# A change to a kernel

A Trainium2 kernel in raw Bass. Each change is traced through the code before it is run; then its result is given, and at the end why.

## The inputs

From the reference program:

~~~python
D_MODEL = 1024
BATCH = 1
SEQ = 512
DEPTH = 2
CHUNK = 64
N_META = 16
N_A_LAYERS = DEPTH // 2
N_B_LAYERS = DEPTH - N_A_LAYERS
S5_GROUP = 16
S5_GROUPS = D_MODEL // S5_GROUP
S5_STATE = 64
S5_MIN_STEP = 1e-3
S5_MAX_STEP = 1e-1
N_HEADS = 16
N_KV_HEADS = 4
HEAD_DIM = 64
GQ = N_HEADS // N_KV_HEADS
WINDOW = 128
WINDOW_CHUNKS = WINDOW // CHUNK
FFN_DIM = 2816
CONV_WIDTH = 3
RMS_EPS = 1e-6
NEG_INF = -1e30
kernel_name = 'yoco_s5_swa_sink_convffn_meta'
_drawn_inputs = setup_inputs
def setup_inputs(seed: int = 0) -> dict:
    key = jax.random.key(seed)
    ks = jax.random.split(key, 24)
    nrm = jax.random.normal
    f32 = jnp.float32
    D, F, G, P, Hc = D_MODEL, FFN_DIM, S5_GROUPS, S5_STATE, S5_GROUP
    qd, kvd = N_HEADS * HEAD_DIM, 2 * N_KV_HEADS * HEAD_DIM
    n_idx = jnp.arange(P, dtype=f32)
    return {
        'x': nrm(ks[0], (BATCH, SEQ, D), f32),
        'meta': nrm(ks[1], (N_META, D), f32),
        's5_norm': 1.0 + 0.02 * nrm(ks[2], (N_A_LAYERS, D), f32),
        's5_lambda_re': -0.5 + 0.01 * nrm(ks[3], (N_A_LAYERS, G, P), f32),
        's5_lambda_im': math.pi * n_idx + 0.01 * nrm(ks[4], (N_A_LAYERS, G, P), f32),
        's5_log_step': jax.random.uniform(ks[5], (N_A_LAYERS, G), f32, math.log(S5_MIN_STEP), math.log(S5_MAX_STEP)),
        's5_b_re': nrm(ks[6], (N_A_LAYERS, G, P, Hc), f32) * (2 * Hc) ** -0.5,
        's5_b_im': nrm(ks[7], (N_A_LAYERS, G, P, Hc), f32) * (2 * Hc) ** -0.5,
        's5_c_re': nrm(ks[8], (N_A_LAYERS, G, Hc, P), f32) * (2 * P) ** -0.5,
        's5_c_im': nrm(ks[9], (N_A_LAYERS, G, Hc, P), f32) * (2 * P) ** -0.5,
        's5_d': nrm(ks[10], (N_A_LAYERS, D), f32),
        's5_w_glu': nrm(ks[11], (N_A_LAYERS, D, 2 * D), f32) * D ** -0.5,
        'kv_norm': 1.0 + 0.02 * nrm(ks[12], (D,), f32),
        'w_kv': nrm(ks[13], (D, kvd), f32) * D ** -0.5,
        'attn_norm': 1.0 + 0.02 * nrm(ks[14], (N_B_LAYERS, D), f32),
        'w_q': nrm(ks[15], (N_B_LAYERS, D, qd), f32) * D ** -0.5,
        'sinks': 0.5 * nrm(ks[16], (N_B_LAYERS, N_HEADS), f32),
        'w_o': nrm(ks[17], (N_B_LAYERS, qd, D), f32) * qd ** -0.5,
        'ffn_norm': 1.0 + 0.02 * nrm(ks[18], (DEPTH, D), f32),
        'ffn_w_up': nrm(ks[19], (DEPTH, D, 2 * F), f32) * D ** -0.5,
        'ffn_conv': nrm(ks[20], (DEPTH, CONV_WIDTH, 2 * F), f32) * CONV_WIDTH ** -0.5,
        'ffn_w_down': nrm(ks[21], (DEPTH, F, D), f32) * F ** -0.5,
        'final_norm': 1.0 + 0.02 * nrm(ks[22], (D,), f32),
    }
def setup_inputs(seed=0):
    import zlib
    import numpy as np
    out = dict(_drawn_inputs(seed))
    spreads = {}
    factors = {'s5_norm': 5.671,
     's5_lambda_re': 8.0,
     's5_b_re': 2.898,
     's5_b_im': 2.92,
     's5_c_re': 2.888,
     's5_c_im': 2.876,
     'kv_norm': 8.0,
     'attn_norm': 8.0,
     'sinks': 4.288,
     'ffn_norm': 2.784,
     'final_norm': 2.825}
    for name, (base, spread) in spreads.items():
        noise = np.random.default_rng([zlib.crc32(name.encode()), seed]).standard_normal(out[name].shape)
        drawn = base * np.exp(spread * noise) if base else spread * noise
        out[name] = __import__('jax').numpy.asarray(drawn.astype(out[name].dtype))
    for name, factor in factors.items():
        out[name] = (out[name] * factor).astype(out[name].dtype)
    return out
~~~

## The kernel

This version passes the check below. Parts that the changes do not touch are left out, as marked.

~~~python
from contextlib import ExitStack
import numpy as np
import concourse.bass as bass
from concourse import mybir
F32 = mybir.dt.float32
F32R = mybir.dt.float32r
I32 = mybir.dt.int32
ACT = mybir.ActivationFunctionType
ALU = mybir.AluOpType
AX = mybir.AxisListType
P = 128
D = 1024
SEQ = 512
META = 16
L = SEQ + META
HALF = L // 2
KD = D // P
FFN = 2816
KF = FFN // P
EPS = 1e-6
G, S, HC = 64, 64, 16
# ... lines 22 to 27 stand in the diff
NQ = NCH + 1
BAND = 2 * CH
KEYS = BAND + META
HD = 64
HEADS = 16
# ... lines 33 to 48 left out
class Chain:
    def __init__(self, eng, sem):
        self.eng, self.sem, self.base, self.moving, self.k = eng, sem, 0, None, 0
    def did(self, ins):
        self.k += 1
        ins.then_inc(self.sem, 1)
        return self.value()
# ... lines 56 to 60 left out
    def sync(self):
        self.eng.wait_ge(self.sem, self.value())
    def link(self, ins):
        self.did(ins)
        self.sync()
# ... lines 66 to 71 left out
def trunk(nc, x, meta, s5_norm, s5_lambda_re, s5_lambda_im, s5_log_step, s5_b_re, s5_b_im, s5_c_re, s5_c_im,
# ... lines 73 to 78 left out
    def at(name, col, cols, dtype=F32):
        assert first + col + cols <= last, name
        return nc.alloc_sbuf_tensor_at(name, [P, cols], dtype, offset=4 * (first + col))
# ... lines 82 to 84 left out
        def put(self, name, cols, dtype=F32):
            assert self.col + cols <= self.end, (name, self.col + cols - self.end)
            t = at(name, self.col, cols, dtype)
            self.col += (cols + 7) // 8 * 8
            return t
    W_RAW, W_SPL = 2 * KS * P, 4 * KS * P
    Z_K = 0
    Z_H = Z_K + 616
    Z_RAW = Z_H + KD * L
    Z_SPL = Z_RAW + W_RAW
    Z_A = Z_SPL + W_SPL
    Z_B = Z_A + 2 * KD * L
    Z_C = Z_B + 2 * KF * L
    C_COLS = last - first - Z_C
    z = Zone(Z_K, Z_H - Z_K)
    ident = z.put("ident", P)
# ... lines 101 to 111 left out
    raw = at("raw", Z_RAW, W_RAW)[:].rearrange("p (b c) -> p b c", b=2)
    zs = Zone(Z_SPL, W_SPL)
    w_hi = zs.put("w_hi", W_SPL // 2, F32R)[:].rearrange("p (b c) -> p b c", b=2)
    w_lo = zs.put("w_lo", W_SPL // 2, F32R)[:].rearrange("p (b c) -> p b c", b=2)
    tiles = lambda t, n: t[:].rearrange("p (k n) -> p k n", k=n)
    za = Zone(Z_A, 2 * KD * L)
    xa_hi = tiles(za.put("xa_hi", KD * L, F32R), KD)
    xa_lo = tiles(za.put("xa_lo", KD * L, F32R), KD)
    zb = Zone(Z_B, 2 * KF * L)
    act_hi = tiles(zb.put("act_hi", KF * L, F32R), KF)
    act_lo = tiles(zb.put("act_lo", KF * L, F32R), KF)
    f32 = lambda ap: ap.bitcast(F32)
    def tile_of(t, m, a=0, b=L):
        return t[:, m, a:b] if isinstance(m, int) else t[:, bass.ds(m, 1), a:b].rearrange("p a n -> p (a n)")
    def column(t, m):
        return t[:, m:m + 1] if isinstance(m, int) else t[:, bass.ds(m, 1)]
# ... lines 128 to 134 stand in the diff
            for r in range(2)]
# ... lines 136 to 157 stand in the diff
    pi = zp.put("pm_int", P, I32)
    lst = zp.put("lst", 2)
    stp = zp.put("stp", 2)
    se = {n: zp.put("se_" + n, 2) for n in ("a", "b", "c", "d")}
    sei = zp.put("se_int", 2, I32)
    g5row = zp.put("g5row", TH)
# ... lines 164 to 167 left out
    win_t = zh.put("win_t", 2 * 2 * 4 * TH)[:].rearrange("p (b r q t h) -> p b r q t h", b=2, r=2, q=4, t=T)
    win = zh.put("win", 2 * 2 * 4 * P)[:].rearrange("p (b r q s) -> p b r q s", b=2, r=2, q=4)
    zr = Zone(Z_RAW, W_RAW)
    bbar = [zr.put(f"bbar{r}", PAIRS * HC)[:].rearrange("p (q h) -> p q h", q=PAIRS) for r in range(2)]
# ... lines 172 to 177 stand in the diff
    zs = Zone(Z_SPL, W_SPL)
    kern = zs.put("kern", 2 * 8 * TH)[:].rearrange("p (b q c) -> p b q c", b=2, q=8)
    zs = Zone(Z_SPL + 4 * TH * 7, W_SPL - 4 * TH * 7)
    bpad = [zs.put(f"bpad{r}", PAIRS * 2 * HC)[:].rearrange("p (q g h) -> p q g h", q=PAIRS, g=2) for r in range(2)]
    zc = Zone(Z_C, C_COLS)
    rinv = zc.put("rinv", L)
# ... lines 184 to 192 left out
    zc = Zone(Z_C + 3 * L + 2 * L, 2 * (L + 2) + 2 * L + L)
# ... lines 194 to 198 left out
    zb = Zone(Z_B, 2 * KF * L)
# ... lines 200 to 205 left out
    za = Zone(Z_A, 2 * KD * L)
# ... lines 207 to 213 left out
    za = Zone(Z_A, 2 * KD * L)
# ... lines 215 to 222 left out
    with ctx:
        sem = lambda name: ctx.enter_context(nc.semaphore(name))
# ... lines 225 to 227 left out
        raw_landed = [sem("raw_landed0"), sem("raw_landed1")]
        hi_done, lo_done, slab_used = sem("hi_done"), sem("lo_done"), sem("slab_used")
        act_chain, dve_chain, pool_chain = sem("act_chain"), sem("dve_chain"), sem("pool_chain")
        consts_set, x_in, par_in, rows_in, b_in, c_in, g5_in, d_in, xt_in = (
            sem(n) for n in ("consts_set", "x_in", "par_in", "rows_in", "b_in", "c_in", "g5_in", "d_in", "xt_in"))
        angles_ready, sincos_ready, par_ready, ssq5_ready, rst5_ready, xn_ready = (
            sem(n) for n in ("angles_ready", "sincos_ready", "par_ready", "ssq5_ready", "rst5_ready", "xn_ready"))
        s5_full = sem("s5_full")
# ... lines 236 to 242 stand in the diff
        glu_x_hi = sem("glu_x_hi")
        glu_sig, glu_mul, ubuf_zero = sem("glu_sig"), sem("glu_mul"), sem("ubuf_zero")
        RES = ("glu", "dn0", "o", "dn1")
        h_done, sq_done, acc_zero, acc_done, x_hi_done, x_lo_done = (
            {p: sem(f"{n}_{p}") for p in RES} for n in ("h_done", "sq_done", "acc_zero", "acc_done", "x_hi_done",
                                                        "x_lo_done"))
        stat_full, stat_read, rinv_ready = (
            {p: sem(f"{n}_{p}") for p in ("glu", "dn0", "o")} for n in ("stat_full", "stat_read", "rinv_ready"))
        UPS = ("up0", "up1")
        up_evicted, tap_done, conv_gate, silu_done, act_done, act_hi_done, act_lo_done = (
            {p: sem(f"{n}_{p}") for p in UPS} for n in ("up_evicted", "tap_done", "conv_gate", "silu_done", "act_done",
                                                        "act_hi_done", "act_lo_done"))
        dint_set, dist_abs, dist_set, pads_zero = (sem(n) for n in ("dint_set", "dist_abs", "dist_set", "pads_zero"))
        kv_evicted, v_full, v_copied, kv_written, k_in, v_in = (
            sem(n) for n in ("kv_evicted", "v_full", "v_copied", "kv_written", "k_in", "v_in"))
        xq_hi_done, xq_lo_done, q_evicted, scores_done, m_ready, exp_done, rden_ready, p_ready = (
            sem(n) for n in ("xq_hi_done", "xq_lo_done", "q_evicted", "scores_done", "m_ready", "exp_done",
                             "rden_ready", "p_ready"))
        pt_full, pt_copied, pv_done, ao_hi_done, ao_lo_done = (
            sem(n) for n in ("pt_full", "pt_copied", "pv_done", "ao_hi_done", "ao_lo_done"))
        hg_done, ot_full, ot_copied, fin_full, fin_rms, fin_rinv, scaled_act, scaled_dve, written = (
# ... lines 264 to 273 stand in the diff
        def full_wait(eng, name):
            eng.wait_ge(s5_full, fill_of[name] + 1)
        def copied_wait(eng, name):
            n = fill_of[name]
            eng.wait_ge(s5_free[n % 4], n // 4 + 1)
        def frees(ins, name):
            ins.then_inc(s5_free[fill_of[name] % 4], 1)
        @block.sync
        def _(sp):
            dma = sp.dma_start
            dma(pm["lr"][0:PAIRS, :], s5_lambda_re[0].rearrange("(q t) s -> q (t s)", t=2)).then_inc(par_in, 16)
            dma(pm["li"][0:PAIRS, :], s5_lambda_im[0].rearrange("(q t) s -> q (t s)", t=2)).then_inc(par_in, 16)
            dma(lst[0:PAIRS, :], s5_log_step[0].rearrange("(q t) -> q t", t=2)).then_inc(par_in, 16)
            dma(xc[0:2, :], meta.rearrange("(c t) d -> c (t d)", t=T)).then_inc(x_in, 16)
            dma(xc[2:NC, :], x[0].rearrange("(c t) d -> c (t d)", t=T)).then_inc(x_in, 16)
            for t in range(T):
                dma(g5row[0:G, t * HC:(t + 1) * HC], s5_norm[0].rearrange("(g h) -> g h", g=G)).then_inc(g5_in, 16)
            for n, g in enumerate((ffn_norm[0], kv_norm, attn_norm[0], ffn_norm[1], final_norm)):
                dma(grow[n * KD:(n + 1) * KD, :], g.rearrange("(k p) -> k p", p=P)).then_inc(rows_in, 16)
# ... lines 293 to 295 left out
            dma(sinkrow[:, :], sinks[0].partition_broadcast(P)).then_inc(rows_in, 16)
            for r, b in enumerate((s5_b_re, s5_b_im)):
                dma(braw[r], b[0].rearrange("(q t) s h -> (t s) q h", t=2)).then_inc(b_in, 16)
            for r, c in enumerate((s5_c_re, s5_c_im)):
                for t in range(2):
                    dma(craw[r][:, :, t, :],
                        c[0].rearrange("g h s -> (g h) s").rearrange("(r q) s -> q r s", r=KD)).then_inc(c_in, 16)
# ... lines 303 to 312 stand in the diff
                for t in range(T):
                    for g2 in range(2):
                        dma(toep[t * HC:(t + 1) * HC, 16 * b:16 * (b + 1), t * HC:TH].rearrange(
                                "p (q g) c -> p q g c", g=2)[:, :, g2],
                            kern[g2 * HC:(g2 + 1) * HC, b % 2, :, 0:TH - t * HC]).then_inc(toep_in[b], 16)
            def load(buf, src, nk, split):
                if split is not None:
# ... lines 320 to 327 stand in the diff
                with sp.Fori(start, turns) as i:
                    cols = [sp.snap(i * (2 * P) + c) for c in (0, other, P, other + P)]
                    split = [sp.snap(i * 4 + (base + n - 1)) for n in range(4)]
                    for n in range(4):
                        load(n % 2, w[:, :, bass.ds(cols[n], P)], KD, split[n])
            def down(w, base):
                with sp.Fori(0, KD) as i:
                    col = sp.snap(i * P)
# ... lines 336 to 408 left out
        def _(act):
            chain = Chain(act, act_chain)
            run = nc.scalar.activation
# ... lines 412 to 426 left out
            for t in range(T):
                if t >= 2:
                    chain.wait(chain.value() - 1)
# ... lines 430 to 432 left out
            run(ssq5[0:NC, :], ssq5[0:NC, :], ACT.Sqrt, scale=1.0 / D, bias=eps[0:NC, :]).then_inc(ssq5_ready, 1)
            act.wait_ge(rst5_ready, 1)
            for t in range(T):
                run(xn[0:NC, :, t, :], xc[0:NC, t * D:(t + 1) * D].rearrange("c (g h) -> c g h", g=G), ACT.Copy,
                    scale=rst5[0:NC, t:t + 1]).then_inc(xn_ready, 1)
            for r in range(2):
                name = f"c{r}"
                full_wait(act, name)
                for t in range(2):
                    part = slice(t * S, (t + 1) * S)
                    ins = run(cpow[r][part, :, 0, :].rearrange("p (b x) h -> p b x h", b=2),
# ... lines 444 to 474 stand in the diff
                    full_wait(act, f"t{k - 2}")
                for half in range(2):
                    ins = run(gy[0:NC, k % 2].rearrange("c t (b g h) -> c b g t h", b=2, h=HC)[:, half],
# ... lines 478 to 491 stand in the diff
                    act.wait_ge(acc_done[p], m - 1)
                run(sq[:, par, :], tile_of(h, m), ACT.Square).then_inc(sq_done[p], 1)
                if g is not None:
                    mi = m if isinstance(m, int) else act.snap(m)
                    run(tile_of(xa_hi, mi), tile_of(h, mi), ACT.Copy, scale=column(gain(g), mi)
                        ).then_inc(x_hi_done[p], 1)
            def rms(p):
                act.wait_ge(stat_full[p], 1)
                run(halves(rinv[:, :]), acc_of(3), ACT.Sqrt, scale=1.0 / D, bias=eps[:, :]).then_inc(stat_read[p], 1)
            def gate(m, par):
# ... lines 502 to 504 left out
                run(halves(sig[:, par, :]), acc_of(2 * par + 1), ACT.Sigmoid).then_inc(glu_sig, 1)
# ... lines 506 to 639 left out
            if runs("dn1"):
# ... lines 641 to 644 left out
                for n in (0, 2):
                    run(otok[:, n, :], otok[:, n, :], ACT.Copy, scale=rinv[:, n:n + 1]).then_inc(scaled_act, 1)
        @block.tensor
        def _(pe):
            mm, tr = nc.tensor.matmul, nc.tensor.transpose
            def begin(name):
                n = fill_of[name]
                if n >= 4:
                    pe.wait_ge(s5_free[n % 4], n // 4)
                return slot[n % 4]
            pe.wait_ge(consts_set, 1)
            pe.wait_ge(par_ready, 1)
            pe.wait_ge(g5_in, 16 * T)
            pe.wait_ge(rows_in, 16 * 7)
# ... lines 659 to 664 stand in the diff
                ins = tr(ps[:, 0, 232 + n * 4 * KF:232 + (n + 1) * 4 * KF], crow[0:4 * KF, n * P:(n + 1) * P],
                         ident[0:4 * KF, 0:4 * KF])
            ins.then_inc(s5_full, 1)
            pe.wait_ge(c_in, 64)
            for r in range(2):
                ps = begin(f"c{r}")
# ... lines 671 to 673 left out
                ins.then_inc(s5_full, 1)
            pe.wait_ge(xn_ready, T)
            for b in range(8):
                ps = begin(f"u{b}")
                for n in range(8):
                    ins = tr(ps[:, n // 4, (n % 4) * NC:(n % 4 + 1) * NC], xn[0:NC, 8 * b + n].rearrange("c t h -> c (t h)"),
# ... lines 680 to 685 stand in the diff
                    for q in range(4):
# ... lines 687 to 709 stand in the diff
                    q = 8 * b + n
                    for r in range(2):
# ... lines 712 to 725 stand in the diff
                ps = begin(f"y{k}")
                for n in range(8):
                    g, u = 8 * k + n, 2 * k + n // 4
                    if n % 4 == 0:
                        pe.wait_ge(zpad_ready, u + 1)
                    o = ps[0:NC, n // 4, (n % 4) * TH:(n % 4 + 1) * TH]
                    mm(o, u5[:, g, :], toep[:, g, :], start=True, stop=False)
                    for r in range(2):
                        ins = mm(o, zpad[:, u % 3, (n // 2) % 2, n % 2, r, :],
                                 cpow[r][:, g // 2, 1:T + 1, :].rearrange("p k h -> p (k h)"),
                                 start=False, stop=r == 1)
                    if n == 3:
                        ins.then_inc(zpad_used, 1)
                ins.then_inc(s5_full, 1)
            def operand(k):
                copied_wait(pe, f"y{k}")
                ps = begin(f"t{k}")
# ... lines 743 to 754 stand in the diff
                for k in range(nk):
                    if ready is not None:
                        ready(k)
                    for n, (w, xx) in enumerate(((w_hi, x_hi), (w_hi, x_lo), (w_lo, x_hi))):
                        for half, (a, b) in enumerate(((0, cut), (cut, L))):
                            ins = mm(slot[dst][:, half, 0:b - a], w[:, buf, k * P:(k + 1) * P], xx[:, k0 + k, a:b],
# ... lines 761 to 823 left out
            def attention():
# ... lines 825 to 852 left out
                def heads(j, hp, e, ahead):
# ... lines 854 to 868 left out
                    def product(t):
                        pe.wait_ge(pt_copied, hp * GRP + (t + 1))
                        for n in range(GRP):
                            blk = GRP * t + n
                            for half in range(2):
                                part = slice(half * HD, (half + 1) * HD)
# ... lines 875 to 950 left out
        def _(dve):
            chain = Chain(dve, dve_chain)
            tt, ts, stt = nc.vector.tensor_tensor, nc.vector.tensor_scalar, nc.vector.scalar_tensor_tensor
            copy = nc.vector.tensor_copy
# ... lines 955 to 972 left out
            def cmul(o, a, b, tmp):
                tt(o[0], a[0], b[0], ALU.mult)
                tt(tmp[0], a[1], b[1], ALU.mult)
                tt(o[1], a[0], b[1], ALU.mult)
                chain.did(tt(tmp[1], a[1], b[0], ALU.mult))
                chain.sync()
                tt(o[0], o[0], tmp[0], ALU.subtract)
                chain.did(tt(o[1], o[1], tmp[1], ALU.add))
                chain.sync()
# ... lines 982 to 1024 left out
            nc.vector.reciprocal(rst5[0:NC, :], ssq5[0:NC, :]).then_inc(rst5_ready, 1)
            full_wait(dve, "par")
            ps = fslot("par")
            for r in range(2):
                copy(lpow[r][:, 1, :], ps[:, 0, r * PAIRS:(r + 1) * PAIRS])
# ... lines 1030 to 1035 stand in the diff
                copy(sink[part, :], sinkrow[part, :].rearrange("p (a b) -> p a b", b=2)[:, :, half])
            last = copy(conv_w[:, :], ps[:, 0, 232:232 + 12 * KF])
# ... lines 1038 to 1055 stand in the diff
                    ins = copy(bpad[r][part, :, g2, :], bbar[r][part, :, :])
            ins.then_inc(bpad_ready, 1)
            def in_map(b):
                if b >= 2:
                    full_wait(dve, f"w{b - 2}")
# ... lines 1061 to 1067 stand in the diff
                tt(o[1], lp[0], bb[1], ALU.mult)
                link(tt(tmp[1], lp[1], bb[0], ALU.mult))
                tt(o[0], o[0], tmp[0], ALU.subtract)
                tt(o[1], o[1], tmp[1], ALU.add).then_inc(win_t_ready, 1)
                dve.wait_ge(win_t_ready, b + 1)
            dve.wait_ge(xn_ready, T)
            in_map(0)
            in_map(1)
            for b in range(8):
                full_wait(dve, f"u{b}")
                g8 = slice(8 * b, 8 * b + 8)
                frees(tt(u5[:, g8, :].rearrange("p (a g) c -> p a g c", a=2),
# ... lines 1080 to 1110 stand in the diff
                for half in range(2):
                    view = lambda t: t[:, k, :].rearrange("p (c b t) -> p b t c", b=2, t=T // 2)[:, half]
# ... lines 1113 to 1128 stand in the diff
                tt(hm, acc_of(e), hm, ALU.add).then_inc(h_done[p], 1)
                if g is not None:
                    dve.wait_ge(x_hi_done[p], m + 1)
                    stt(tile_of(xa_lo, m), tile_of(h, m), column(gain(g), m), f32(tile_of(xa_hi, m)),
                        ALU.mult, ALU.subtract).then_inc(x_lo_done[p], 1)
            def inverse_rms(p, scaled=False):
# ... lines 1135 to 1137 left out
                if scaled:
                    ts(rinv8[:, :], rinv[:, :], HD ** -0.5, None, ALU.mult).then_inc(rinv_ready[p], 1)
# ... lines 1140 to 1155 left out
            def up(p, l, before):
# ... lines 1157 to 1178 left out
                par = [0]
# ... lines 1180 to 1191 left out
            def attention():
# ... lines 1193 to 1203 left out
                def q_out(hp, e):
# ... lines 1205 to 1207 left out
                    for x in range(2):
                        part = slice(x * HD, (x + 1) * HD)
# ... lines 1210 to 1291 left out
        def _(pool):
            chain = Chain(pool, pool_chain)
            link = chain.link
            tt, ts, memset = nc.gpsimd.tensor_tensor, nc.gpsimd.tensor_scalar, nc.gpsimd.memset
# ... lines 1296 to 1301 left out
            pool.wait_ge(consts_set, 1)
            link(tt(diag2[0:2 * HC, :], ident[0:2 * HC, 0:HC], ident[0:2 * HC, HC:2 * HC], ALU.add))
            tt(dskip[0:2 * HC], drow[0:2 * HC], diag2[0:2 * HC, None, :].to_broadcast([2 * HC, PAIRS, HC]), ALU.mult
               ).then_inc(dskip_ready, 1)
# ... lines 1306 to 1318 stand in the diff
                link(tt(o[0], o[0], tmp, ALU.add))
# ... lines 1320 to 1335 stand in the diff
                   ).then_inc(lo_done, 1)
            def add_square(p, m, par):
                pool.wait_ge(sq_done[p], m + 1)
                if isinstance(m, int) and m == 0:
# ... lines 1340 to 1342 left out
                tt(acc[:, :], acc[:, :], sq[:, par, :], ALU.add).then_inc(acc_done[p], 1)
# ... lines 1344 to 1380 left out
            def down(p, base, nxt):
                def tile(m, e, last):
                    if is0(m):
                        pool.wait_ge(act_done[{"dn0": "up0", "dn1": "up1"}[p]], KF)
                        if p == "dn0":
                            pool.wait_ge(stat_full["glu"], 1)
                            d = dint[:, :].rearrange("p (n j) -> p n j", n=NQ)
                            for half in range(2):
                                part = slice(half * CH, (half + 1) * CH)
# ... lines 1390 to 1476 left out
~~~

## The check

Each version is built for the chip and then run in the instruction-level simulator with its race detector on. The run must end, and the outputs must be finite and agree with the reference within bounds. A version can fail by a data race, a semaphore race, a deadlock, NaN or inf, wrong values, a read of memory that it has not written, or a refusal by the build. The simulator fills memory that was never written with NaN and refuses most reads of bytes that still belong to an earlier tile. The race detector takes semaphore waits and drains, with what follows from them, as order. Queue order serves between TensorE's matmuls and transposes, except in the row-tile case below; on another engine it does not order a compute instruction's write after an earlier compute instruction's read, whatever the distance. It also counts as data races, when nothing orders them, two engines on one PSUM bank and 32-partition quadrant, reads included; two matmuls from different row tiles of one tiling mode into one bank and quadrant; and two Pool instructions in which different Q7 cores both read or both write the same 16 partitions, the cores being counted from each operand's start partition. A wait on an engine's compute instruction covers its earlier compute instructions. Most reads of SBUF or PSUM bytes last written under another tensor's name are refused, padding included.

## Change 1, to the kernel above

~~~diff
--- before.py
+++ after.py
@@ -22,6 +22,7 @@
 T = 8
 NC = L // T
 PAIRS = G // 2
+NV = NC - 1
 TH = T * HC
 CH = 64
 NCH = SEQ // CH
@@ -128,7 +129,6 @@
     za = Zone(Z_A, 2 * KD * L)
     xc = za.put("xc", T * D)
     za = Zone(Z_A, 2 * KD * L)
-    xt = za.put("xt", 5 * D)
     zb = Zone(Z_B, 2 * KF * L)
     u5 = zb.put("u5", G * NC)[:].rearrange("p (g c) -> p g c", g=G)
     cpow = [zb.put(f"cpow{r}", PAIRS * (T + 1) * HC)[:].rearrange("p (q k h) -> p q k h", q=PAIRS, k=T + 1)
@@ -136,22 +136,23 @@
     toep = zb.put("toep", G * TH)[:].rearrange("p (g c) -> p g c", g=G)
     xn = at("xn", Z_B + G * NC + 2 * PAIRS * (T + 1) * HC, G * TH)[:].rearrange(
         "p (g t h) -> p g t h", g=G, t=T)
-    dtmp = [zb.put(f"dtmp{n}", 512) for n in range(2)]
-    ptmp = zb.put("ptmp", 4 * (T + 1) * HC)
+    zpad = zb.put("zpad", 3 * 8 * NC)[:].rearrange("p (u q g r c) -> p u q g r c", u=3, q=2, g=2, r=2)
+    Z_ZPAD = zb.col - 3 * 8 * NC
+    ltmp = [at(f"ltmp{n}", Z_ZPAD + 512 * n, 512) for n in range(2)]
+    xt = at("xt", Z_B + G * NC + 2 * PAIRS * (T + 1) * HC, 4 * D)
+    xt_meta = at("xt_meta", Z_B + G * NC + PAIRS * (T + 1) * HC, D)
+    dtmp = [at(f"dtmp{n}", Z_A + 14 * L + 520 * n, 520) for n in range(2)]
     zc = Zone(Z_C, C_COLS)
-    zst = zc.put("zst", 2 * PAIRS * NC)[:].rearrange("p (q r c) -> p q r c", q=PAIRS, r=2)
+    phase = zc.put("phase", PAIRS * 2 * NV)[:].rearrange("p (q r c) -> p q r c", q=PAIRS, r=2)
+    zrot = zc.put("zrot", 2 * 8 * NV)[:].rearrange("p (b q r c) -> p b q r c", b=2, q=4, r=2)
     gy = zc.put("gy", 2 * T * P)[:].rearrange("p (b t c) -> p b t c", b=2, t=T)
     lpow = [zc.put(f"lpow{r}", PAIRS * (T + 1))[:].rearrange("p (k q) -> p k q", k=T + 1) for r in range(2)]
     coef = [zc.put(f"coef{r}", PAIRS) for r in range(2)]
-    l8a = zc.put("l8a", 2 * PAIRS)[:].rearrange("p (q r) -> p q r", r=2)
-    l8b = zc.put("l8b", 2 * PAIRS)[:].rearrange("p (q r) -> p q r", r=2)
-    st1 = zc.put("st1", 2 * PAIRS)[:].rearrange("p (q r) -> p q r", r=2)
-    st2 = zc.put("st2", 2 * PAIRS)[:].rearrange("p (q r) -> p q r", r=2)
+    rho = zc.put("rho", PAIRS)
+    ph = [zc.put(f"ph{n}", 2 * PAIRS)[:].rearrange("p (r q) -> p r q", r=2) for n in range(2)]
     gain5 = zc.put("gain5", G)
     ssq5 = zc.put("ssq5", T)
     rst5 = zc.put("rst5", T)
-    zpad = at("zpad", Z_B + G * NC + 2 * PAIRS * (T + 1) * HC + G * TH, 3 * 8 * NC)[:].rearrange(
-        "p (u q g r c) -> p u q g r c", u=3, q=2, g=2, r=2)
     zp = Zone(Z_C, 2 * PAIRS * NC)
     pm = {n: zp.put("pm_" + n, P) for n in ("lr", "li", "ar", "ai", "r", "th", "n", "s", "c", "a", "b", "d",
                                             "lbr", "lbi", "cr", "ci")}
@@ -172,6 +173,7 @@
     dskip = zr.put("dskip", PAIRS * HC)[:].rearrange("p (q h) -> p q h", q=PAIRS)
     drow = zr.put("drow", PAIRS * HC)[:].rearrange("p (q h) -> p q h", q=PAIRS)
     diag2 = zr.put("diag2", HC)
+    ptmp = zr.put("ptmp", 4 * T * HC)
     zs = Zone(Z_SPL, W_SPL)
     braw = [zs.put(f"braw{r}", PAIRS * HC)[:].rearrange("p (q h) -> p q h", q=PAIRS) for r in range(2)]
     craw = [zs.put(f"craw{r}", KD * 2 * S)[:].rearrange("p (r t s) -> p r t s", r=KD, t=2) for r in range(2)]
@@ -236,7 +238,7 @@
         s5_free = [sem(f"s5_free{n}") for n in range(4)]
         lpow_ready, cpow_ready, dskip_ready, toep_zero = (
             sem(n) for n in ("lpow_ready", "cpow_ready", "dskip_ready", "toep_zero"))
-        win_t_ready, scan_done, kern_d_ready = (sem(n) for n in ("win_t_ready", "scan_done", "kern_d_ready"))
+        win_t_ready, kern_d_ready = (sem(n) for n in ("win_t_ready", "kern_d_ready"))
         bpad_ready, zpad_zero, zpad_ready, zpad_used = (
             sem(n) for n in ("bpad_ready", "zpad_zero", "zpad_ready", "zpad_used"))
         toep_in = [sem(f"toep_in{b}") for b in range(4)]
@@ -264,10 +266,11 @@
             sem(n) for n in ("hg_done", "ot_full", "ot_copied", "fin_full", "fin_rms", "fin_rinv", "scaled_act",
                              "scaled_dve", "written"))
         block = ctx.enter_context(nc.Block())
-        fills = (["par", "c0", "c1"] + [f"u{b}" for b in range(8)]
-                 + [name for b in range(8) for name in (f"w{b}", f"v{b}")]
-                 + [f"g{b}" for b in range(4)] + [f"h{k}" for k in range(KD)]
-                 + ["y0"] + [name for k in range(1, KD) for name in (f"y{k}", f"t{k - 1}")] + [f"t{KD - 1}"])
+        fills = ["par", "c0", "c1"] + [f"u{b}" for b in range(8)]
+        for b in range(8):
+            fills += [f"w{b}", f"v{b}"] + [f"g{b // 2}"] * (b % 2 == 0)
+            fills += [f"y{b - 2}"] * (b >= 2) + [f"t{b - 3}"] * (b >= 3)
+        fills += ["y6", "t5", "y7", "t6", "h0", "h1", "h2", "h3", "t7", "h4", "h5", "h6", "h7"]
         fill_of = {name: n for n, name in enumerate(fills)}
         fslot = lambda name: slot[fill_of[name] % 4]
         N_FILLS = [len([n for n in range(len(fills)) if n % 4 == k]) for k in range(4)]
@@ -303,10 +306,6 @@
             for g2 in range(2):
                 dma(drow[g2 * HC:(g2 + 1) * HC], s5_d[0].rearrange("(q g h) -> g q h", g=2, h=HC)[g2].partition_broadcast(HC)
                     ).then_inc(d_in, 16)
-            full_wait(sp, "u7")
-            dma(xt[:, 0:4 * D].rearrange("p (n d) -> p n d", n=4), x[0].rearrange("(n p) d -> p n d", p=P)
-                ).then_inc(xt_in, 16)
-            dma(xt[0:META, 4 * D:5 * D], meta).then_inc(xt_in, 16)
             sp.wait_ge(toep_zero, 1)
             for b in range(4):
                 sp.wait_ge(kern_d_ready, b + 1)
@@ -320,8 +319,12 @@
                     sp.wait_ge(hi_done, split)
                     sp.wait_ge(lo_done, split)
                 dma(raw[:, buf, 0:nk * P].rearrange("p (k c) -> p k c", k=nk), src).then_inc(raw_landed[buf], 16)
+            sp.wait_ge(win_t_ready, 8)
             load(0, glu_v[:, :, 0:P], KD, None)
             load(1, glu_v[:, :, D:D + P], KD, None)
+            full_wait(sp, "y3")
+            dma(xt[:, :].rearrange("p (n d) -> p n d", n=4), x[0].rearrange("(n p) d -> p n d", p=P)).then_inc(xt_in, 16)
+            dma(xt_meta[0:META, :], meta).then_inc(xt_in, 16)
             load(0, glu_v[:, :, P:2 * P], KD, 1)
             load(1, glu_v[:, :, D + P:D + 2 * P], KD, 2)
             def two_streams(w, start, turns, other, base):
@@ -444,31 +447,18 @@
                               fslot(name)[part, :, :].rearrange("p b (x t h) -> p b x t h", t=2, h=HC)[:, :, :, t, :],
                               ACT.Copy, scale=(1.0, -1.0)[r])
                 frees(ins, name)
-            for b in range(8):
+            def input_map(b):
                 name = f"w{b}"
                 full_wait(act, name)
-                ins = run(win[:, b % 2].rearrange("p r q s -> p r (q s)"), fslot(name)[:, :, :], ACT.Copy)
-                frees(ins, name)
-            for b in range(4):
+                frees(run(win[:, b % 2].rearrange("p r q s -> p r (q s)"), fslot(name)[:, :, :], ACT.Copy), name)
+            def kernels(b):
                 name = f"g{b}"
                 full_wait(act, name)
                 if b >= 2:
                     act.wait_ge(toep_in[b - 2], 32 * T)
                 frees(run(kern[0:2 * HC, b % 2].rearrange("p (a q) c -> p a (q c)", a=2), fslot(name)[0:2 * HC, :, :],
                           ACT.Copy), name)
-            for k in range(KD):
-                name = f"h{k}"
-                full_wait(act, name)
-                run(h[:, k, 0:META + 2 * P], fslot(name)[:, 0, 0:META + 2 * P], ACT.Copy)
-                frees(run(h[:, k, META + 2 * P:L], fslot(name)[:, 1, 0:2 * P], ACT.Copy), name)
-            def glu_operand(k):
-                name = f"t{k}"
-                full_wait(act, name)
-                for half in range(2):
-                    ins = run(xa_hi[:, k, :].rearrange("p (c b t) -> p b t c", b=2, t=T // 2)[:, half],
-                              fslot(name)[:, half, 0:4 * NC].rearrange("p (t c) -> p t c", t=4), ACT.Copy)
-                ins.then_inc(glu_x_hi, 1)
-            for k in range(KD):
+            def gelu(k):
                 name = f"y{k}"
                 full_wait(act, name)
                 if k >= 2:
@@ -478,14 +468,39 @@
                               fslot(name)[0:NC, half, :].rearrange("p (g t h) -> p g t h", g=4, t=T),
                               ACT.Gelu_apprx_tanh)
                 frees(ins, name)
-                if k == 0:
-                    for b in range(4):
-                        act.wait_ge(toep_in[b], 32 * T)
-                    act.wait_ge(raw_landed[0], 16)
-                    run(w_hi[:, 0, 0:KD * P], raw[:, 0, 0:KD * P], ACT.Copy).then_inc(hi_done, 1)
-                if k >= 1:
-                    glu_operand(k - 1)
-            glu_operand(KD - 1)
+            def glu_operand(k):
+                name = f"t{k}"
+                full_wait(act, name)
+                for half in range(2):
+                    ins = run(xa_hi[:, k, :].rearrange("p (c b t) -> p b t c", b=2, t=T // 2)[:, half],
+                              fslot(name)[:, half, 0:4 * NC].rearrange("p (t c) -> p t c", t=4), ACT.Copy)
+                ins.then_inc(glu_x_hi, 1)
+            def stream(k):
+                name = f"h{k}"
+                full_wait(act, name)
+                run(h[:, k, 0:META + 2 * P], fslot(name)[:, 0, 0:META + 2 * P], ACT.Copy)
+                frees(run(h[:, k, META + 2 * P:L], fslot(name)[:, 1, 0:2 * P], ACT.Copy), name)
+            for b in range(8):
+                input_map(b)
+                if b % 2 == 0:
+                    kernels(b // 2)
+                if b >= 2:
+                    gelu(b - 2)
+                if b >= 3:
+                    glu_operand(b - 3)
+            gelu(6)
+            glu_operand(5)
+            gelu(7)
+            glu_operand(6)
+            for b in range(4):
+                act.wait_ge(toep_in[b], 32 * T)
+            act.wait_ge(raw_landed[0], 16)
+            run(w_hi[:, 0, 0:KD * P], raw[:, 0, 0:KD * P], ACT.Copy).then_inc(hi_done, 1)
+            for k in (0, 2):
+                stream(k)
+            glu_operand(7)
+            for k in (4, 6):
+                stream(k)
             def residual(p, m, par, g):
                 act.wait_ge(h_done[p], m + 1)
                 if not isinstance(m, int) or m >= 2:
@@ -659,6 +674,8 @@
             ps = begin("par")
             for n, name in enumerate(("lbr", "lbi", "cr", "ci")):
                 tr(ps[:, 0, n * PAIRS:(n + 1) * PAIRS], pm[name][0:PAIRS, :], ident[0:PAIRS, 0:PAIRS])
+            for n, name in enumerate(("r", "c", "s")):
+                tr(ps[:, 1, n * PAIRS:(n + 1) * PAIRS], pm[name][0:PAIRS, :], ident[0:PAIRS, 0:PAIRS])
             tr(ps[:, 0, 128:128 + G], g5row[0:G, :], ident[0:G, 0:G])
             tr(ps[:, 0, 192:192 + 5 * KD], grow[0:5 * KD, :], ident[0:5 * KD, 0:5 * KD])
             for n in range(3):
@@ -680,6 +697,8 @@
                              ident[0:NC, 0:NC])
                 ins.then_inc(s5_full, 1)
             for b in range(8):
+                copied_wait(pe, f"u{b}")
+            def input_map(b):
                 pe.wait_ge(win_t_ready, b + 1)
                 ps = begin(f"w{b}")
                 for r in range(2):
@@ -687,23 +706,18 @@
                         ins = tr(ps[:, r, q * P:(q + 1) * P],
                                  win_t[:, b % 2, r, q].rearrange("p t h -> p (t h)"), ident[:, :])
                 ins.then_inc(s5_full, 1)
+            def additions(b):
                 copied_wait(pe, f"w{b}")
-                if b == 0:
-                    for n in range(8):
-                        copied_wait(pe, f"u{n}")
                 ps = begin(f"v{b}")
                 for q in range(4):
                     for r in range(2):
                         for t in range(2):
-                            col = ((q % 2) * 2 + r) * (NC - 1)
-                            ins = mm(ps[t * S:(t + 1) * S, q // 2, col:col + NC - 1],
+                            col = ((q % 2) * 2 + r) * NV
+                            ins = mm(ps[t * S:(t + 1) * S, q // 2, col:col + NV],
                                      win[:, b % 2, r, q, t * S:(t + 1) * S],
-                                     u5[:, 2 * (4 * b + q) + t, 0:NC - 1], start=True, stop=True)
+                                     u5[:, 2 * (4 * b + q) + t, 0:NV], start=True, stop=True)
                 ins.then_inc(s5_full, 1)
-            copied_wait(pe, "c0")
-            copied_wait(pe, "c1")
-            pe.wait_ge(bpad_ready, 1)
-            for b in range(4):
+            def kernels(b):
                 pe.wait_ge(cpow_ready, 2 * b + 2)
                 ps = begin(f"g{b}")
                 for n in range(8):
@@ -712,14 +726,6 @@
                         ins = mm(ps[0:2 * HC, n // 4, (n % 4) * TH:(n % 4 + 1) * TH],
                                  bpad[r][:, q].rearrange("p g h -> p (g h)"),
                                  cpow[r][:, q, 0:T, :].rearrange("p k h -> p (k h)"), start=r == 0, stop=r == 1)
-                ins.then_inc(s5_full, 1)
-            pe.wait_ge(xt_in, 32)
-            for k in range(KD):
-                ps = begin(f"h{k}")
-                tr(ps[:, 0, 0:META], xt[0:META, 4 * D + k * P:4 * D + (k + 1) * P], ident[0:META, 0:META])
-                for n in range(4):
-                    col = (META, META + P, 0, P)[n]
-                    ins = tr(ps[:, n // 2, col:col + P], xt[:, n * D + k * P:n * D + (k + 1) * P], ident[:, :])
                 ins.then_inc(s5_full, 1)
             def outputs(k):
                 pe.wait_ge(toep_in[k // 2], 32 * T)
@@ -743,12 +749,36 @@
                 for t in range(T):
                     ins = tr(ps[:, t // 4, (t % 4) * NC:(t % 4 + 1) * NC], gy[0:NC, k % 2, t, :], ident[0:NC, 0:NC])
                 ins.then_inc(s5_full, 1)
-            pe.wait_ge(scan_done, NC - 1)
-            outputs(0)
-            for k in range(1, KD):
-                outputs(k)
-                operand(k - 1)
-            operand(KD - 1)
+            def stream(k):
+                ps = begin(f"h{k}")
+                tr(ps[:, 0, 0:META], xt_meta[0:META, k * P:(k + 1) * P], ident[0:META, 0:META])
+                for n in range(4):
+                    col = (META, META + P, 0, P)[n]
+                    ins = tr(ps[:, n // 2, col:col + P], xt[:, n * D + k * P:n * D + (k + 1) * P], ident[:, :])
+                ins.then_inc(s5_full, 1)
+            for b in range(8):
+                input_map(b)
+                additions(b)
+                if b == 0:
+                    copied_wait(pe, "c0")
+                    copied_wait(pe, "c1")
+                    pe.wait_ge(bpad_ready, 1)
+                if b % 2 == 0:
+                    kernels(b // 2)
+                if b >= 2:
+                    outputs(b - 2)
+                if b >= 3:
+                    operand(b - 3)
+            outputs(6)
+            operand(5)
+            outputs(7)
+            operand(6)
+            pe.wait_ge(xt_in, 32)
+            for k in range(4):
+                stream(k)
+            operand(7)
+            for k in range(4, KD):
+                stream(k)
             def slab(s, buf, dst, x_hi, x_lo, k0=0, nk=KD, opens=True, closes=True, ready=None, cut=HALF):
                 pe.wait_ge(hi_done, s + 1)
                 pe.wait_ge(lo_done, s + 1)
@@ -1030,6 +1060,8 @@
                 copy(coef[r][:, :], ps[:, 0, (2 + r) * PAIRS:(3 + r) * PAIRS])
                 nc.vector.memset(lpow[r][:, 0, :], 1.0 - r)
             copy(gain5[:, :], ps[:, 0, 128:128 + G])
+            copy(rho[:, :], ps[:, 1, 0:PAIRS])
+            copy(ph[0], ps[:, 1, PAIRS:3 * PAIRS].rearrange("p (r q) -> p r q", r=2))
             copy(gains[:, :], ps[:, 0, 192:192 + 5 * KD])
             for half in range(2):
                 part = slice(half * CH, (half + 1) * CH)
@@ -1038,18 +1070,15 @@
             frees(last, "par")
             copied_wait(dve, "par")
             for n in (1, 2, 4):
-                tmp = [dtmp[r][:, 0:n * PAIRS].rearrange("p (k q) -> p k q", k=n) for r in range(2)]
+                tmp = [ltmp[r][:, 0:n * PAIRS].rearrange("p (k q) -> p k q", k=n) for r in range(2)]
                 cmul([lpow[r][:, n + 1:2 * n + 1, :] for r in range(2)], [lpow[r][:, 1:n + 1, :] for r in range(2)],
                      [lpow[r][:, n:n + 1, :].to_broadcast([P, n, PAIRS]) for r in range(2)], tmp)
-            nc.vector.memset(zst[:, :, :, 0], 0.0)
-            for r in range(2):
-                copy(l8a[:, :, r], lpow[0][:, T, :])
-                ins = ts(l8b[:, :, r], lpow[1][:, T, :], (-1.0, 1.0)[r], None, ALU.mult)
-            ins.then_inc(lpow_ready, 1)
+            tt(rho[:, :], rho[:, :], rho[:, :], ALU.mult).then_inc(lpow_ready, 1)
+            dve.wait_ge(lpow_ready, 1)
             dve.wait_ge(b_in, 32)
             cmul([bbar[r][:, :, :] for r in range(2)],
                  [coef[r][:, :, None].to_broadcast([P, PAIRS, HC]) for r in range(2)], braw,
-                 [dtmp[r][:, :].rearrange("p (q h) -> p q h", q=PAIRS) for r in range(2)])
+                 [ltmp[r][:, :].rearrange("p (q h) -> p q h", q=PAIRS) for r in range(2)])
             for r in range(2):
                 for g2 in range(2):
                     part = slice(g2 * S, (g2 + 1) * S)
@@ -1061,7 +1090,7 @@
                 lp = [lpow[r][:, T - 1::-1, 4 * b:4 * b + 4].rearrange("p t q -> p q t")[:, :, :, None]
                       .to_broadcast([P, 4, T, HC]) for r in range(2)]
                 bb = [bbar[r][:, 4 * b:4 * b + 4, None, :].to_broadcast([P, 4, T, HC]) for r in range(2)]
-                tmp = [dtmp[r][:, :].rearrange("p (q t h) -> p q t h", q=4, t=T) for r in range(2)]
+                tmp = [dtmp[r][:, 0:512].rearrange("p (q t h) -> p q t h", q=4, t=T) for r in range(2)]
                 o = [win_t[:, b % 2, r] for r in range(2)]
                 tt(o[0], lp[0], bb[0], ALU.mult)
                 tt(tmp[0], lp[1], bb[1], ALU.mult)
@@ -1080,31 +1109,60 @@
                          fslot(f"u{b}")[:, :, 0:4 * NC].rearrange("p a (g c) -> p a g c", g=4),
                          gain5[:, g8].rearrange("p (a g) -> p a g", a=2)[:, :, :, None].to_broadcast([P, 2, 4, NC]),
                          ALU.mult), f"u{b}")
-            for b in range(8):
-                full_wait(dve, f"v{b}")
-                frees(copy(zst[:, 4 * b:4 * b + 4, :, 1:NC].rearrange("p (a q) r c -> p a (q r) c", a=2),
-                           fslot(f"v{b}")[:, :, 0:4 * (NC - 1)].rearrange("p a (x c) -> p a x c", x=4)), f"v{b}")
-                if b + 2 < 8:
-                    in_map(b + 2)
-            copied_wait(dve, "v7")
-            chain.sync()
-            for c in range(NC - 1):
-                cur, nxt = zst[:, :, :, c], zst[:, :, :, c + 1]
-                tt(st1, l8a, cur, ALU.mult)
-                link(tt(st2, l8b, cur[:, :, 1::-1], ALU.mult))
-                link(tt(st1, st1, st2, ALU.add))
-                tt(nxt, nxt, st1, ALU.add).then_inc(scan_done, 1)
-                dve.wait_ge(scan_done, c + 1)
-            def pad_states(u):
-                if u >= 3:
-                    if (u - 3) % 2 == 0:
-                        dve.wait_ge(zpad_used, (u - 3) // 2 + 1)
-                    else:
-                        full_wait(dve, f"y{(u - 3) // 2}")
-                for g2 in range(2):
-                    part = slice(g2 * S, (g2 + 1) * S)
-                    ins = copy(zpad[part, u % 3, :, g2], zst[part, 2 * u:2 * u + 2])
-                ins.then_inc(zpad_ready, 1)
+            for n in range(3):
+                if n < 2:
+                    chain.did(tt(rho[:, :], rho[:, :], rho[:, :], ALU.mult))
+                src = [ph[n % 2][:, r, :] for r in range(2)]
+                dst = [ph[1 - n % 2][:, r, :] for r in range(2)] if n < 2 else [phase[:, :, r, 0] for r in range(2)]
+                cmul(dst, src, src, [dtmp[r][:, 0:PAIRS] for r in range(2)])
+            def phases(q0):
+                pq = phase[:, q0:q0 + PAIRS // 2]
+                n = 1
+                while n < NV:
+                    m = min(n, NV - n)
+                    cmul([pq[:, :, r, n:n + m] for r in range(2)], [pq[:, :, r, 0:m] for r in range(2)],
+                         [pq[:, :, r, n - 1:n].to_broadcast([P, PAIRS // 2, m]) for r in range(2)],
+                         [dtmp[r][:, 0:m * PAIRS // 2].rearrange("p (q c) -> p q c", c=m) for r in range(2)])
+                    n += m
+            ab = [dtmp[r][:, :].rearrange("p (q r c) -> p q r c", q=4, r=2) for r in range(2)]
+            def turn(q0, n):
+                return [phase[:, q0:q0 + n, r, None, :].to_broadcast([P, n, 2, NV]) for r in range(2)]
+            def scan(b):
+                name, z = f"v{b}", zrot[:, b % 2]
+                full_wait(dve, name)
+                for a in range(2):
+                    cs, q2 = turn(4 * b + 2 * a, 2), slice(2 * a, 2 * a + 2)
+                    v = fslot(name)[:, a, 0:4 * NV].rearrange("p (q r c) -> p q r c", q=2, r=2)
+                    tt(ab[0][:, q2], v, cs[0], ALU.mult)
+                    ins = tt(ab[1][:, q2], v[:, :, 1::-1, :], cs[1], ALU.mult)
+                frees(ins, name)
+                copied_wait(dve, name)
+                tt(z[:, :, 0], ab[0][:, :, 0], ab[1][:, :, 0], ALU.add)
+                link(tt(z[:, :, 1], ab[0][:, :, 1], ab[1][:, :, 1], ALU.subtract))
+                for q in range(4):
+                    for r in range(2):
+                        ins = nc.vector.tensor_tensor_scan(
+                            z[:, q, r, :], rho[:, 4 * b + q:4 * b + q + 1].to_broadcast([P, NV]), z[:, q, r, :],
+                            0.0, ALU.mult, ALU.add)
+                chain.did(ins)
+            def states(b):
+                z, cs = zrot[:, b % 2], turn(4 * b, 4)
+                chain.sync()
+                tt(ab[0], z, cs[0], ALU.mult)
+                link(tt(ab[1], z[:, :, 1::-1, :], cs[1], ALU.mult))
+                for u in (2 * b, 2 * b + 1):
+                    if u >= 3:
+                        if (u - 3) % 2 == 0:
+                            dve.wait_ge(zpad_used, (u - 3) // 2 + 1)
+                        else:
+                            full_wait(dve, f"y{(u - 3) // 2}")
+                    q2 = slice(2 * (u % 2), 2 * (u % 2) + 2)
+                    for g2 in range(2):
+                        part = slice(g2 * S, (g2 + 1) * S)
+                        o = zpad[part, u % 3, :, g2]
+                        tt(o[:, :, 0, 1:NC], ab[0][part, q2, 0], ab[1][part, q2, 0], ALU.subtract)
+                        ins = tt(o[:, :, 1, 1:NC], ab[0][part, q2, 1], ab[1][part, q2, 1], ALU.add)
+                    ins.then_inc(zpad_ready, 1)
             def glu_x_low(k):
                 name = f"t{k}"
                 dve.wait_ge(glu_x_hi, k + 1)
@@ -1113,16 +1171,29 @@
                     ins = tt(view(xa_lo), fslot(name)[:, half, 0:4 * NC].rearrange("p (t c) -> p t c", t=4),
                              f32(view(xa_hi)), ALU.subtract)
                 frees(ins, name)
+            def stream(k):
+                name = f"h{k}"
+                full_wait(dve, name)
+                copy(h[:, k, 0:META + 2 * P], fslot(name)[:, 0, 0:META + 2 * P])
+                frees(copy(h[:, k, META + 2 * P:L], fslot(name)[:, 1, 0:2 * P]), name)
+            phases(0)
             dve.wait_ge(zpad_zero, 1)
-            for u in range(3):
-                pad_states(u)
-            for k in range(KD):
-                for u in (2 * k + 3, 2 * k + 4):
-                    if u < 2 * KD:
-                        pad_states(u)
-                if k >= 1:
-                    glu_x_low(k - 1)
-            glu_x_low(KD - 1)
+            for b in range(8):
+                if b == 4:
+                    phases(PAIRS // 2)
+                scan(b)
+                if b + 2 < 8:
+                    in_map(b + 2)
+                states(b)
+                if b >= 3:
+                    glu_x_low(b - 3)
+            glu_x_low(5)
+            glu_x_low(6)
+            for k in (1, 3):
+                stream(k)
+            glu_x_low(7)
+            for k in (5, 7):
+                stream(k)
             def update(p, m, e, g, last_slab):
                 dve.wait_ge(slab_used, last_slab)
                 hm = halves(tile_of(h, m))
@@ -1306,13 +1377,13 @@
             pool.wait_ge(lpow_ready, 1)
             copied_wait(pool, "c0")
             copied_wait(pool, "c1")
-            for b in range(8):
+            def output_maps(b):
                 q4 = slice(4 * b, 4 * b + 4)
                 c0 = [cpow[r][:, q4, 0, None, :].to_broadcast([P, 4, T, HC]) for r in range(2)]
                 lp = [lpow[r][:, 1:T + 1, q4].rearrange("p k q -> p q k")[:, :, :, None].to_broadcast([P, 4, T, HC])
                       for r in range(2)]
                 o = [cpow[r][:, q4, 1:T + 1, :] for r in range(2)]
-                tmp = ptmp[:, 0:4 * T * HC].rearrange("p (q k h) -> p q k h", q=4, k=T)
+                tmp = ptmp[:, :].rearrange("p (q k h) -> p q k h", q=4, k=T)
                 tt(o[0], c0[0], lp[0], ALU.mult)
                 link(tt(tmp, c0[1], lp[1], ALU.mult))
                 tt(o[1], c0[1], lp[0], ALU.mult)
@@ -1320,16 +1391,23 @@
                 link(tt(tmp, c0[0], lp[1], ALU.mult))
                 tt(o[1], o[1], tmp, ALU.subtract).then_inc(cpow_ready, 1)
                 pool.wait_ge(cpow_ready, b + 1)
+            def skip(b):
+                copied_wait(pool, f"g{b}")
+                kd = kern[0:2 * HC, b % 2, :, 0:HC]
+                tt(kd, kd, dskip[0:2 * HC, 8 * b:8 * (b + 1), :], ALU.add).then_inc(kern_d_ready, 1)
+            output_maps(0)
+            output_maps(1)
+            pool.wait_ge(bpad_ready, 1)
+            memset(zpad, 0.0).then_inc(zpad_zero, 1)
             for b in range(8):
                 copied_wait(pool, f"u{b}")
             memset(toep[:, :, :], 0.0).then_inc(toep_zero, 1)
-            pool.wait_ge(win_t_ready, 8)
-            memset(zpad, 0.0).then_inc(zpad_zero, 1)
             pool.wait_ge(dskip_ready, 1)
-            for b in range(4):
-                copied_wait(pool, f"g{b}")
-                kd = kern[0:2 * HC, b % 2, :, 0:HC]
-                tt(kd, kd, dskip[0:2 * HC, 8 * b:8 * (b + 1), :], ALU.add).then_inc(kern_d_ready, 1)
+            for b in range(2, 8):
+                output_maps(b)
+                if b % 2 == 0:
+                    skip(b // 2 - 1)
+            skip(3)
             def low(s, buf, nk):
                 pool.wait_ge(hi_done, s + 1)
                 tt(w_lo[:, buf, 0:nk * P], raw[:, buf, 0:nk * P], f32(w_hi[:, buf, 0:nk * P]), ALU.subtract
~~~

### Trace

Step 1. Hunks in order.
- `NV = NC - 1`: NC = 66, so NV = 65.
- Layout: `dtmp` moves to Z_A+14L. `ltmp` shares bytes with `zpad`, `xt` with `toep`/`xn`, and `xt_meta` with `cpow1`. `phase`, `zrot`, `rho` and `ph` are new in Z_C; `ptmp` goes to the raw zone.
- Semaphores: `scan_done` goes.
- `fills`: the order is interleaved (w, v, g, y, t, then h).
- SP: the xt loads go after y3, and the raw loads get a wait on `win_t_ready`.
- ACT: the s5 work becomes one loop over b, and the h copies are split with DVE.
- PE: the same interleaving, plus three transposes into bank 1 of "par".
- DVE: the stepwise scan becomes phases, scan and states, with `ab` laid over `dtmp`.
- Pool: output maps are interleaved with skips, and `zpad` is cleared early.

Step 2. Do `fills` and the PE order agree? par, c0, c1 are 0 to 2 and u0..u7 are 3 to 10. Then w0 11, v0 12, g0 13, w1 14, v1 15, w2 16, v2 17, g1 18, y0 19, w3 20, v3 21, y1 22, t0 23, w4 24, v4 25, g2 26, y2 27, t1 28. The tail is y6 42, t5 43, y7 44, t6 45, h0..h3 46 to 49, t7 50, h4..h7 51 to 54. PE calls input_map, additions, kernels, outputs(b-2), operand(b-3) in that order, so the order agrees.

Step 3. Do the new aliases collide?
- `xt` spans 4096 columns over `toep`, which is groups 0 to 31. `full_wait(sp, "y3")` covers outputs 0 to 3, which read exactly those groups.
- `xt_meta` spans 1024 columns of cpow1. At 144 columns per pair that is pairs 0 to 7, used by y0 and y1 and by kernel g0, all before y3.
- `dtmp` at 7392 overlaps the tail of `xc` (8192 columns). `dve.wait_ge(xn_ready, T)` precedes the first `in_map`, so the ACT reads of xc are over.
- `zpad` over `ltmp`: Pool waits `bpad_ready`, which DVE signals after the last `ltmp` use. The memset writes every byte under the new name before any read.

Step 4. Can a raw load overwrite `bbar`, `dskip` or `ptmp` too soon? SP reaches the loads only after its loop has waited for `kern_d_ready` 4. Pool's skip(3) is its last use of `dskip` and follows output_maps(7), so `ptmp` is finished too. `win_t_ready` 8 covers bbar.

Step 5. Does the power arithmetic hold? `rho` is squared once before `lpow_ready` and twice in the n loop, giving the eighth power. `ph` goes ph0, ph1, ph0, phase, also the eighth. Each `cmul` ends in `chain.sync()`. The source r, c, s transposes occupy 96 columns of bank 1, and DVE reads them after `full_wait(dve, "par")`.

Step 6. `ab` is the same memory as `dtmp`, and three users share it: scan, in_map and states. Take DVE iteration b = 0.
- scan(0) writes `ab` and waits `copied_wait(dve, name)`. It then reads `ab` into z, the second read being `link(...)`, so both reads are covered by a wait.
- in_map(2) writes `dtmp`. Its reads are covered by `dve.wait_ge(win_t_ready, b + 1)`.
- states(0) does `chain.sync()`, writes `ab[0]` and `ab[1]`, and links.
- For u = 0 and u = 1 it reads `ab[0][part, q2, ...]` and `ab[1][part, q2, ...]` into zpad. The last instruction of each u carries `ins.then_inc(zpad_ready, 1)`. Nothing on DVE waits for that increment.

Step 7. Next comes b = 1. `glu_x_low` needs b >= 3, so it is skipped. scan(1) begins with `full_wait(dve, "v1")`, that is s5_full >= 16, then `tt(ab[0][:, q2], v, cs[0], ALU.mult)` with q2 = 0:2. Those bytes were read by the u = 0 instructions of states(0). Does the v1 wait bring an order along indirectly? PE makes v1 after w1, after `copied_wait(pe, "w1")` and after slot 3 is freed by w0. None of these waits on `zpad_ready`. PE first looks at `zpad_ready` in outputs(0), fill 19, after v1. The path is therefore empty. `copied_wait(dve, name)` in scan(1) comes only after the writes to `ab`.

Step 8. Could DVE queue order close it? The check says that outside TensorE queue order does not order a compute instruction's write after an earlier compute instruction's read, whatever the distance. The Trainium skill's VectorE page likewise says the pipeline drain between operations is a start-to-start gap and not a visibility fence. The rest of the code keeps to this: `cmul` syncs before its temporaries are reused, and Pool links its read of `tmp` before writing it again. So states(0) reading and scan(1) writing `ab` is an unordered pair. The same pair recurs for states(1) and scan(2), whose v2 wait precedes any use of `zpad_ready` 3 or 4. At b = 4, phases(16) also writes `dtmp` after unawaited reads in states(3).

Step 9. Does the interleaving also block? Look at DVE b = 3: scan(3), in_map(5), states(3), then glu_x_low(0). In states(3), u = 7 gives (7-3)%2 == 0, so `dve.wait_ge(zpad_used, 3)`. The third increment comes from outputs(2), which is y2. y2 is fill 27, slot 3, and begin waits `s5_free[3]` >= 6. The sixth release of slot 3 (after fills 3, 7, 11, 15, 19) is t0, fill 23. ACT's `glu_operand` does not free it; only DVE's `glu_x_low(0)` does, after states(3). DVE waits on PE and PE waits on DVE, so this is a certain deadlock.

Step 10. Are earlier iterations free of it? states(1) needs `zpad_used` 1 from y0, slot 3, previously v1, freed by scan(1). states(2) needs 2 from y1, slot 2, previously g1, freed by ACT. Both proceed, so the cycle bites only at b = 3.

Step 11. Weighing. Two faults are found, both independent of timing. The unordered write to `ab` over bytes that states(0) read occurs at the start of iteration 1. The slot cycle stops the engines at iteration 3. With the race detector running alongside, the race should be met first. The forecast is a data race on `dtmp`/`ab`, with the deadlock as the next candidate should the detector let that pair go.

Verdict before the run: it fails with a data race (chance of passing: 3 in 100).

### Result

The version failed with a data race.

~~~text
RaceCondition: Single-core race (core 0)
WRITE(dtmp0_75) without proper synchronization with prior op READ(dtmp0_75) which is DVE instruction #226, but this WRITE is only synchronized with DVE instructions through #225.
Prior Instruction I-6616 : DVE TensorTensor wait:S[dve_chain]>=82 out=[dt.float32@zpad_70_set+1:[[1584, 64], [264, 2], [1, 65]]] in=[dt.float32@dtmp0_75_set:[[520, 64], [130, 2], [1, 65]], dt.float32@dtmp1_76_set:[[520, 64], [130, 2], [1, 65]]] op=AluOpType.subtract 
Current Instruction I-6625 : DVE TensorTensor wait:S[s5_full]>=16 out=[dt.float32@dtmp0_75_set:[[520, 128], [1, 260]]] in=[dt.float32@slot3_set:[[1024, 128], [1, 260]], dt.float32@phase_77_set+520:[[4160, 128], [130, 2], [0, 2], [1, 65]]] op=AluOpType.mult 
~~~

## Trying a fix

Steps 6 to 8 found this race: I-6616 is a `zpad` subtract of states(0) reading `dtmp0`/`dtmp1`, and I-6625 is scan(1)'s first write, whose `s5_full` >= 16 is the v1 fill. The repair waits for `zpad_ready` at the end of `states`, which covers phases(16) too, and moves `glu_x_low` ahead of `states`, breaking step 9's cycle.

~~~diff
--- before.py
+++ after.py
@@ -1164,4 +1164,5 @@
                         ins = tt(o[:, :, 1, 1:NC], ab[0][part, q2, 1], ab[1][part, q2, 1], ALU.add)
                     ins.then_inc(zpad_ready, 1)
+                dve.wait_ge(zpad_ready, 2 * b + 2)
             def glu_x_low(k):
                 name = f"t{k}"
@@ -1185,7 +1186,7 @@
                 if b + 2 < 8:
                     in_map(b + 2)
-                states(b)
                 if b >= 3:
                     glu_x_low(b - 3)
+                states(b)
             glu_x_low(5)
             glu_x_low(6)
~~~

After states(b) the count is exactly 2b+2, so every read of `ab` precedes the next scan or phases. With `glu_x_low(b - 3)` first, t0 is freed before states(3) waits for y2; t(b-3) itself needs only states(b-2), and the later slots follow likewise. Its `xa_lo` tiles 0 to 4 end below 14L, clear of `dtmp`. Remaining risk: left-out lines, such as whether `pm` keeps plain sine and cosine, and the new scan's values. Chance of passing: 80 in 100.

The patched version passed the check.

The pass confirms that the two edits together satisfy the check; the patched version was not run on a chip. The wait orders the reads, and the moved call lets t0 be freed before `states(3)` waits. No run tested either hunk alone, so neither is proven alone. The whole change is kept. At b = 7 the wait is more than needed: the next writes to those bytes are in `glu_x_low(6)`, whose `glu_x_hi` wait follows t6, and PE makes t6 after `outputs(7)` has waited for `zpad_ready` 16.

## Why change 1 failed

The deciding rule is the check's: outside TensorE, queue order does not order a compute instruction's write after an earlier compute instruction's read. A wait on the last `zpad_ready` increment of a turn covers that turn's reads. The earlier kernel had no such view: `pad_states` read `zst`, and its `dtmp` reads ended in waits.

The second rule is that a slot release must not stand on its engine behind a wait that depends on it. In the earlier kernel the output fills were not interleaved with the additions.

Whether a chip is harmed by this pair stays open: the Trainium skill's VectorE page measures stale reads after writes, not a write overtaking a read eight DVE instructions back.

The trace in hindsight. Steps 6 to 8 decided it and name the reported pair. Step 6 is false in "three users share it: scan, in_map and states": the three `cmul` calls on `ph` and `phases` use `dtmp` too, as step 8 itself says of `phases`.

The deadlock of step 9 recounts correctly, but the race stopped the run at iteration 1, so the deadlock was never run. The patched version lacks it, since `glu_x_low(b - 3)` now precedes `states(b)`. Step 10's "the cycle bites only at b = 3" is too narrow: the engines stop there first, but the same order of calls would close a cycle at b = 5. There `states(5)`, u = 11, waits for `zpad_used` 5 from y4, fill 36, slot 0, which needs t2, fill 32, freed by `glu_x_low(2)` after `states(5)`.

The result settles which fault is met first. The left-out lines carried no deciding weight.

To carry over. When a rewrite turns a scratch buffer into one shared by successive loop stages on an engine other than TensorE, check that the last reads of each turn are ordered before the next turn's first write, by a wait or an explicit drain on that engine, the wait covering them directly or through waits on other engines. Then check that each slot release a wait depends on comes before that wait on its own engine.
